# A change to a kernel

A Trainium2 kernel in raw Bass. Each change is traced through the code before it is run; then its result is given, and at the end why.

## The inputs

From the reference program:

~~~python
D_MODEL = 1024
BATCH = 1
SEQ = 256
DEPTH = 2
HEAD_DIM = 64
A_HEADS = D_MODEL // (4 * HEAD_DIM)
A_VDIM = 2 * HEAD_DIM
B_HEADS = D_MODEL // (2 * HEAD_DIM)
C_HEADS = D_MODEL // HEAD_DIM
Q_BLOCK = 128
N_GROUPS = 4
EXPERTS_PER_GROUP = 4
N_EXPERTS = N_GROUPS * EXPERTS_PER_GROUP
TOP_K = 2
D_EXPERT = D_MODEL
MOE_BLOCK = 128
EPS = 1e-6
N_EVEN = (DEPTH + 1) // 2
N_ODD = DEPTH // 2
kernel_name = 'hybrid_diff_stickbreak_fox_hmoe'
_drawn_inputs = setup_inputs
def setup_inputs(seed: int = 0) -> dict:
    key = jax.random.key(seed)
    ks = iter(jax.random.split(key, 32))
    nrm = lambda shape, scale: jax.random.normal(next(ks), shape, jnp.float32) * scale
    gain = lambda shape: 1.0 + nrm(shape, 0.02)
    d = D_MODEL
    return {
        'x': nrm((BATCH, SEQ, d), 1.0),
        'norm_mix_g': gain((DEPTH, d)),
        'norm_ffn_g': gain((DEPTH, d)),
        'ab_w_in': nrm((N_EVEN, d, 3 * d), d ** -0.5),
        'a_q_gain': gain((N_EVEN, HEAD_DIM)),
        'a_k_gain': gain((N_EVEN, HEAD_DIM)),
        'a_lam_q1': nrm((N_EVEN, HEAD_DIM), 0.1),
        'a_lam_k1': nrm((N_EVEN, HEAD_DIM), 0.1),
        'a_lam_q2': nrm((N_EVEN, HEAD_DIM), 0.1),
        'a_lam_k2': nrm((N_EVEN, HEAD_DIM), 0.1),
        'a_subln_g': gain((N_EVEN, A_VDIM)),
        'ab_w_out': nrm((N_EVEN, d, d), d ** -0.5),
        'c_w_in': nrm((N_ODD, d, 3 * d + C_HEADS), d ** -0.5),
        'c_b_f': jax.random.uniform(next(ks), (N_ODD, C_HEADS), jnp.float32, 2.0, 5.0),
        'c_q_gain': gain((N_ODD, HEAD_DIM)),
        'c_k_gain': gain((N_ODD, HEAD_DIM)),
        'c_w_out': nrm((N_ODD, d, d), d ** -0.5),
        'moe_w_group': nrm((DEPTH, d, N_GROUPS), d ** -0.5),
        'moe_b_group': nrm((DEPTH, N_GROUPS), 0.01),
        'moe_w_router': nrm((DEPTH, d, N_EXPERTS), d ** -0.5),
        'moe_b_router': nrm((DEPTH, N_EXPERTS), 0.01),
        'moe_w_gate': nrm((DEPTH, N_EXPERTS, d, D_EXPERT), d ** -0.5),
        'moe_w_up': nrm((DEPTH, N_EXPERTS, d, D_EXPERT), d ** -0.5),
        'moe_w_down': nrm((DEPTH, N_EXPERTS, D_EXPERT, d), D_EXPERT ** -0.5),
    }
def setup_inputs(seed=0):
    import zlib
    import numpy as np
    out = dict(_drawn_inputs(seed))
    spreads = {}
    factors = {'a_lam_k2': 3.506,
     'c_q_gain': 8.0,
     'c_k_gain': 5.213,
     'moe_b_group': 4.358,
     'moe_b_router': 5.781}
    for name, (base, spread) in spreads.items():
        noise = np.random.default_rng([zlib.crc32(name.encode()), seed]).standard_normal(out[name].shape)
        drawn = base * np.exp(spread * noise) if base else spread * noise
        out[name] = __import__('jax').numpy.asarray(drawn.astype(out[name].dtype))
    for name, factor in factors.items():
        out[name] = (out[name] * factor).astype(out[name].dtype)
    return out
~~~

## The kernel

This version passes the check below. Parts that the changes do not touch are left out, as marked.

~~~python
import math
from contextlib import ExitStack
# ... lines 3 to 8 stand in the diff
ACT = mybir.ActivationFunctionType
AX_X = mybir.AxisListType.X
P = 128
D = 1024
T = 256
NT = T // P
NC = D // P
HALF = D // 2
SUB = NC // 2
COLS = 512
UNITS = 6
UNIT = SUB * D
HD = 64
A_HEADS, B_HEADS, C_HEADS = 4, 8, 16
JOBS = 8
N_GROUPS, PER_GROUP = 4, 4
N_EXPERTS = N_GROUPS * PER_GROUP
NR = N_GROUPS + N_EXPERTS
RING = 8
# ... lines 28 to 40 left out
PLAN = [EVEN_UNITS, ODD_UNITS]
class LayerSignals:
    def __init__(self, nc, ctx, layer):
        def sem(name):
            return ctx.enter_context(nc.semaphore(f"{name}_{layer}"))
        self.squares_summed = sem("squares_summed")
        self.rsq_in = sem("rsq_in")
        self.rsq_guess = sem("rsq_guess")
# ... lines 49 to 54 stand in the diff
        self.sumsq_psum = sem("sumsq_psum")
        self.root_done = sem("root_done")
# ... lines 57 to 63 left out
        self.pt_act = sem("pt_act")
        self.o_psum = sem("o_psum")
# ... lines 66 to 79 stand in the diff
        self.xt_ready = sem("xt_ready")
        self.gate_exp = sem("gate_exp")
# ... lines 82 to 93 left out
        self.unit_loaded = [sem(f"unit_loaded{u}") for u in range(RING)]
        self.unit_used = [sem(f"unit_used{u}") for u in range(RING)]
# ... lines 96 to 101 left out
        else:
            self.pt_dve = sem("pt_dve")
            self.forget_psum = sem("forget_psum")
            self.forget_abs = sem("forget_abs")
            self.forget_ln = sem("forget_ln")
            self.cum_ready = sem("cum_ready")
def trunk(nc, x, norm_mix_g, norm_ffn_g, ab_w_in, a_q_gain, a_k_gain, a_lam_q1, a_lam_k1, a_lam_q2,
          a_lam_k2, a_subln_g, ab_w_out, c_w_in, c_b_f, c_q_gain, c_k_gain, c_w_out, moe_w_group,
          moe_b_group, moe_w_router, moe_b_router, moe_w_gate, moe_w_up, moe_w_down, out):
    with ExitStack() as ctx:
        def sb(name, shape, dt=F32):
# ... lines 113 to 124 stand in the diff
        probs = sb("probs", [P, 4, SW])
        pT = sb("pT", [P, 4, SW])
        pT_flat = pT[:, :, :].rearrange("p a b -> p (a b)")
        squares = [pT_flat[:, COLS * i:COLS * (i + 1)] for i in range(2)]
# ... lines 129 to 151 left out
        lam_s = sb("lam_s", [P, 4])
        neg_lam = sb("neg_lam", [P, 1])
        wf3 = sb("wf3", [P, NC, 96])
        b_f = sb("b_f", [96, 1])
# ... lines 156 to 165 left out
        forget = [probs_flat[0:96, T * i:T * (i + 1)] for i in range(5)]
# ... lines 167 to 171 left out
        rt = v_flat[:, 64:64 + 14 * NT * 4].rearrange("p (k t n) -> p k t n", k=14, t=NT)
        picked = v_flat[:, 192:224].rearrange("p (t g e) -> p t g e", t=NT, g=N_GROUPS)
        chosen_f = v_flat[:, 224:256].rearrange("p (t e) -> p t e", t=NT)
        weight_of = v_flat[:, 256:256 + NT * (ROUNDS * N_EXPERTS + 1)].rearrange("p (t e) -> p t e", t=NT)
        chosen_bf = sb("chosen_bf", [P, NT, N_EXPERTS], BF16)
# ... lines 177 to 189 left out
        bank = [ctx.enter_context(nc.psum_tensor(f"bank{i}", [P, COLS], F32)) for i in range(8)]
        ACC, GATE, UP, Y, MISC = bank[0:4], bank[4], bank[5], bank[6], bank[7]
        O_BANK, SUM_BANK = bank[6], bank[7]
# ... lines 193 to 200 left out
        forget_loaded = sem("forget_loaded")
        forget_zeroed = sem("forget_zeroed")
        tables_made = sem("tables_made")
        lam_sums = sem("lam_sums")
# ... lines 205 to 210 stand in the diff
        CONSTS = 16
        GAINS, PARAMS = 16 * 8, 16 * 13
        ROUTER, FORGET, WIN = 16 * 12, 16 * 9, 16 * 2
        w_in = [ab_w_in[0], c_w_in[0]]
        w_out = [ab_w_out[0], c_w_out[0]]
        norm_steps = [sum(2 for k, _ in units if k == "norm") for units in PLAN]
        SUBLN = 4
        def is_b(layer, job):
            return layer == 0 and job >= A_HEADS
# ... lines 220 to 228 stand in the diff
            names = ("mix", "qk", "sub", "ffn") if layer == 0 else ("mix", "qk", "ffn")
            return names.index(which) + 1
        def place(k, u):
            return (UNITS * k + u) % RING, (UNITS * k + u) // RING
        def turns(quad, k):
            return quad * QUAD + k
        def used(s, quad, k, u):
            slot, lap = place(k, u)
# ... lines 237 to 248 left out
        def _(sp):
            for t in range(NT):
                sp.dma_start(x_sb[:, t, :], x[0, t * P:(t + 1) * P, :]).then_inc(x_loaded, 16)
            def load(dst, src, signal):
                sp.dma_start(dst, src).then_inc(signal, 16)
            def load_win(layer, u):
                for h in range(2):
                    sp.dma_start(win_view(u)[:, SUB * h:SUB * (h + 1), :],
# ... lines 257 to 268 stand in the diff
                        load(dst[:, i, SUB * h:SUB * (h + 1)],
                             g[i].rearrange("(h p s) -> h p s", h=2, s=SUB)[h], gains_loaded)
            for u in range(UNITS):
                load_win(0, u)
            for i, (q, k) in enumerate(((a_q_gain, a_k_gain), (c_q_gain, c_k_gain))):
                for j, g in enumerate((q, k)):
                    for m in range(2):
                        load(g_qk[HD * m:HD * (m + 1), i, j:j + 1],
                             g[0].rearrange("(p a) -> p a", a=1), params_loaded)
# ... lines 278 to 284 stand in the diff
                for w, c, n in ((moe_w_group, 0, N_GROUPS), (moe_w_router, N_GROUPS, N_EXPERTS)):
                    for h in range(2):
                        load(w_rt[:, i, SUB * h:SUB * (h + 1), c:c + n], rows(w[i])[h],
                             router_loaded)
            sp.wait_ge(forget_zeroed, 2)
            for g in range(3):
                load(b_f[32 * g:32 * g + C_HEADS, :], c_b_f[0].rearrange("(p a) -> p a", a=1),
                     forget_loaded)
                for h in range(2):
                    load(wf3[:, SUB * h:SUB * (h + 1), 32 * g:32 * g + C_HEADS],
                         rows(c_w_in[0])[h, :, :, 3 * D:3 * D + C_HEADS], forget_loaded)
            for layer in range(LAYERS):
                s = layers[layer]
# ... lines 298 to 305 stand in the diff
                sp.wait_ge(s.slots_ready, 1)
                last_quad = sp.value_load(last_quads[0:1, layer:layer + 1],
                                          min_val=N_EXPERTS // QUAD - 1,
                                          max_val=ROUNDS * N_EXPERTS // QUAD - 1)
                with sp.Fori(0, last_quad) as quad:
                    first = (quad & (N_EXPERTS // QUAD - 1)) * QUAD
                    for i in range(LAPS * RING):
                        k, u = (RING + i) // UNITS, (RING + i) % UNITS
                        sp.wait_ge(s.unit_used[i % RING], quad * LAPS + (i // RING + 1))
# ... lines 315 to 320 left out
                for i in range((LAPS - 1) * RING):
                    k, u = (RING + i) // UNITS, (RING + i) % UNITS
                    sp.wait_ge(s.unit_used[i % RING], last_quad * LAPS + (i // RING + 1))
                    load_unit(layer, i % RING, u, N_EXPERTS - QUAD + k)
                if layer + 1 < LAYERS:
                    for u in range(UNITS):
                        sp.wait_ge(s.unit_used[u], last_quad * LAPS + LAPS)
                        load_win(layer + 1, u)
            for q in range(4):
                sp.wait_ge(layers[-1].moe_out, q + 1)
                t, h = q // 2, q % 2
                sp.dma_start(out[0, t * P:(t + 1) * P, HALF * h:HALF * (h + 1)],
                             x_sb[:, t, HALF * h:HALF * (h + 1)]).then_inc(out_stored, 16)
            sp.wait_ge(out_stored, 64)
        @block.gpsimd
        def _(pool):
            steps = [0]
            def own(ins):
                steps[0] += 1
                ins.then_inc(pool_step, 1)
                pool.wait_ge(pool_step, steps[0])
# ... lines 342 to 385 left out
            for g in range(3):
                part = sel_head[32 * g:32 * (g + 1), :]
# ... lines 388 to 392 left out
        def _(act):
            act.preload_act_table_set("natural_log_exp_and_others")
            steps = [0]
            def own(ins):
                steps[0] += 1
                ins.then_inc(act_step, 1)
                act.wait_ge(act_step, steps[0])
# ... lines 400 to 405 stand in the diff
                act.activation(root_y[0:r, 0:c], root_ln[0:r, 0:c], ACT.Exp, scale=-0.5
                               ).then_inc(s.rsq_guess, 1)
            def slots_free(layer, j):
                s = layers[layer]
# ... lines 410 to 413 left out
            def exponentials(layer, j):
                s = layers[layer]
                for m in range(2):
                    slot = 2 * (j % 2) + m
                    if is_b(layer, j):
# ... lines 419 to 426 left out
                        act.activation(z, z, ACT.Ln, bias=1.0).then_inc(s.b_ln, 1)
# ... lines 428 to 432 left out
                    for i in range(NT):
                        k = 2 * m + i
                        last = act.activation(probs[:, slot, map_cols(i)], b[:, map_cols(i)], ACT.Exp,
                                              bias=nmax[:, j % 2, k:k + 1],
                                              accum_out=rsum[:, j % 2, k:k + 1])
                    last.then_inc(s.exp_done, 1)
            def second(layer, j):
                s = layers[layer]
                if is_b(layer, j):
                    slots_free(layer, j)
                    for m in range(2):
                        slot = 2 * (j % 2) + m
# ... lines 445 to 451 left out
                act.activation(pT[:, 2 * (j % 2), :], bank[0][:, 0:SW], ACT.Copy).then_inc(s.pt_act, 1)
            def output(layer, j):
                s = layers[layer]
                act.wait_ge(s.o_psum, j + 1)
                act.activation(oT[:, j, :], O_BANK[:, 0:T], ACT.Copy).then_inc(s.o_ready, 1)
# ... lines 457 to 460 left out
            for layer in range(LAYERS):
                s = layers[layer]
                for t in range(NT):
                    if layer == 0:
                        act.wait_ge(x_loaded, 16 * NT)
                    else:
# ... lines 467 to 475 stand in the diff
                            act.wait_ge(s.sumsq_psum, done - 1)
                        c = first + 2 * (j % 2)
                        act.activation(squares[done % 2],
                                       qkT[:, c:c + 2, :].rearrange("p a b -> p (a b)"), ACT.Square
                                       ).then_inc(s.squared, 1)
                        done += 1
                root_guess(s, roots_before(layer, "qk"), 32, T)
# ... lines 483 to 492 stand in the diff
                    if i < JOBS:
# ... lines 494 to 498 left out
                for t in range(NT):
# ... lines 500 to 509 stand in the diff
                                          max_val=ROUNDS * N_EXPERTS // QUAD - 1)
                with act.Fori(0, last_quad + 1) as quad:
                    for k in range(QUAD):
                        act.wait_ge(*used(s, quad, k, 1))
                        act.activation(gate_e, GATE[:, :], ACT.Exp, scale=-1.0).then_inc(s.gate_exp, 1)
                        act.wait_ge(s.giveT_psum, turns(quad, k + 1))
                        act.activation(giveT, GATE[:, 0:T], ACT.Copy).then_inc(s.giveT_ready, 1)
                        act.wait_ge(*used(s, quad, k, 5))
                        act.activation(y_sb, Y[:, :], ACT.Copy).then_inc(s.y_ready, 1)
        @block.vector
        def _(dve):
            steps = [0]
            def own(ins):
                steps[0] += 1
                ins.then_inc(dve_step, 1)
                dve.wait_ge(dve_step, steps[0])
            ts, tt, stt = nc.vector.tensor_scalar, nc.vector.tensor_tensor, nc.vector.scalar_tensor_tensor
            def root(s, n, src, r, c, count):
                xs, ys, tmp = root_x[0:r, 0:c], root_y[0:r, 0:c], root_t[0:r, 0:c]
                ts(xs, src, 1.0 / count, EPS, ALU.mult, ALU.add).then_inc(s.rsq_in, 1)
# ... lines 530 to 533 left out
            def normalise(layer, which, table):
# ... lines 535 to 543 left out
                for g in range(4):
                    t, h = g // 2, g % 2
                    dve.wait_ge(s.ht_psum, 4 * n + g + 1)
                    tt(hT[:, SUB * h:SUB * (h + 1), P * t:P * (t + 1)],
                       bank[2 + g][:, :].rearrange("p (c t) -> p c t", c=SUB),
                       gains(table, layer, h, P), ALU.mult).then_inc(s.ht_ready, 1)
            def make_tables():
# ... lines 551 to 557 left out
                nc.vector.tensor_reduce(lam_s[:, 0:2], lam_prod, AX_X, ALU.add).then_inc(lam_sums, 1)
# ... lines 559 to 562 left out
                dve.wait_ge(lam_exp, 1)
                own(tt(neg_lam[:, :], lam_s[:, 3:4], lam_s[:, 2:3], ALU.subtract))
                own(ts(neg_lam[:, :], neg_lam[:, :], -LAM_INIT, None, ALU.add))
            def first(layer, j):
# ... lines 567 to 569 left out
                for m in range(2):
                    slot = 2 * (j % 2) + m
# ... lines 572 to 578 left out
            def second(layer, j):
                s = layers[layer]
                slot = 2 * (j % 2)
# ... lines 582 to 610 left out
            def third(layer, j):
                s = layers[layer]
                if layer == 0:
                    return
                dve.wait_ge(s.t_psum, maps_before(layer, j) + 2)
# ... lines 616 to 626 stand in the diff
                own(nc.vector.tensor_tensor_scan(z, ones_bf[0:96, 0:1].to_broadcast([96, T]), lf, 0.0,
                                                 ALU.mult, ALU.add))
                own(nc.vector.tensor_copy(cum[0][:, :], z))
                own(tt(z, z, cum[0][:, :], ALU.subtract))
                own(nc.vector.tensor_copy(cum[1][:, :], z))
                own(tt(z, z, cum[1][:, :], ALU.subtract))
                own(nc.vector.tensor_copy(cum[2][:, :], z))
                for g in range(3):
                    r = slice(32 * g, 32 * (g + 1))
                    nc.vector.tensor_copy(cum_pos[r, :], cum[g][r, :])
                    last = ts(cum_neg[r, :], cum[g][r, :], -1.0, None, ALU.mult)
                last.then_inc(s.cum_ready, 1)
            def first_of(row_max, values, out_ap):
                own(tt(rt[:, 3], values, spread(row_max, [P, NT, 4]), ALU.is_equal))
                d = desc4[:, :].rearrange("p (a k) -> p a k", a=1).to_broadcast([P, NT, 4])
                own(tt(rt[:, 4], rt[:, 3], d, ALU.mult))
                own(nc.vector.tensor_reduce(rt[:, 5, :, 0:1], rt[:, 4], AX_X, ALU.max))
                own(tt(out_ap, d, spread(rt[:, 5, :, 0:1], [P, NT, 4]), ALU.is_equal))
# ... lines 645 to 658 stand in the diff
                for t in range(NT):
                    last = tt(picked[:, t], experts[:, t], in_group[:, t], ALU.mult)
                own(last)
                own(reduce(rt[:, 7], picked[:, :, :, :].rearrange("p t g e -> p t e g"), AX_X, ALU.add))
                own(reduce(rt[:, 8, :, 0:1], rt[:, 7], AX_X, ALU.max))
                first_of(rt[:, 8, :, 0:1], rt[:, 7], rt[:, 9])
                own(stt(rt[:, 10], rt[:, 9], NEG, rt[:, 7], ALU.mult, ALU.add))
# ... lines 666 to 675 stand in the diff
                own(tt(rt[:, 3], rt[:, 9], spread(rt[:, 13, :, 2:3], [P, NT, 4]), ALU.mult))
                own(tt(rt[:, 4], rt[:, 11], spread(rt[:, 13, :, 3:4], [P, NT, 4]), ALU.mult))
                own(tt(rt[:, 3], rt[:, 3], rt[:, 4], ALU.add))
                own(tt(rt[:, 4], rt[:, 9], rt[:, 11], ALU.add))
                for t in range(NT):
                    def over_groups(value):
                        return value[:, t:t + 1, :].to_broadcast([P, N_GROUPS, PER_GROUP])
                    tt(chosen_f[:, t].rearrange("p (g e) -> p g e", g=N_GROUPS), in_group[:, t],
                       over_groups(rt[:, 4]), ALU.mult)
# ... lines 685 to 696 stand in the diff
                for r in range(ROUNDS):
                    last = ts(slot_of[:, :, N_EXPERTS * r:N_EXPERTS * (r + 1)],
# ... lines 699 to 706 left out
            own(nc.vector.memset(wf3[:, :, :], 0.0))
            nc.vector.memset(b_f[:, :], 0.0).then_inc(forget_zeroed, 1)
            nc.vector.memset(slot_of[:, :, ROUNDS * N_EXPERTS:], -1.0).then_inc(forget_zeroed, 1)
# ... lines 710 to 719 stand in the diff
                    else:
                        c = at + 2 * (j % 2)
                        dst = qkT[:, c:c + 2, :].rearrange("p a b -> p (a b)")
                    if kind == "scaled":
                        ts(dst, bank[j % 2][:, :], SCALE, None, ALU.mult).then_inc(s.proj_out, 1)
                    else:
                        nc.vector.tensor_copy(dst, bank[j % 2][:, :]).then_inc(s.proj_out, 1)
                    if j == norm_steps[layer]:
                        dve.wait_ge(s.sumsq_psum, norm_steps[layer])
# ... lines 729 to 733 left out
                    if j >= first_spread:
                        for g in range(applied, min(spreads, applied + 4)):
                            dve.wait_ge(s.root_spread, g + 1)
                            is_k = 1 if 2 * g >= spreads else 0
                            q2 = qkT[:, 2 * g:2 * g + 2, :].rearrange("p a b -> p (a b)")
# ... lines 739 to 746 stand in the diff
                        root(s, roots_before(layer, "sub"), SUM_BANK[0:32, 0:T], 32, T, P
                             ).then_inc(s.root_done, 1)
# ... lines 749 to 762 left out
                for q in range(4):
                    dve.wait_ge(s.out_psum, q + 1)
                    xq = x_sb[:, q // 2, HALF * (q % 2):HALF * (q % 2 + 1)]
                    tt(xq, bank[2 + q][:, :], xq, ALU.add).then_inc(s.x_mixed, 1)
# ... lines 767 to 795 left out
                with dve.Fori(0, last_quad + 1) as quad:
                    for k in range(QUAD):
                        make_take(turns(quad, k + 1))
                        dve.wait_ge(s.gate_exp, turns(quad, k + 1))
                        ts(sig, gate_e, 1.0, None, ALU.add).then_inc(s.gate_plus, 1)
# ... lines 801 to 803 left out
                        tt(sig, GATE[:, :], sig, ALU.mult).then_inc(s.gate_act, 1)
                        dve.wait_ge(s.gate_act, turns(quad, k + 1))
                        dve.wait_ge(*used(s, quad, k, 3))
                        tt(hid, UP[:, :], sig, ALU.mult).then_inc(s.hid_ready, 1)
# ... lines 808 to 819 left out
        def _(pe):
            mm = nc.tensor.matmul
            def tokens_across(s, n):
                for g in range(4):
# ... lines 824 to 828 left out
                    last.then_inc(s.ht_psum, 1)
            def scores(layer, j):
# ... lines 831 to 838 left out
                if is_b(layer, j):
# ... lines 840 to 843 left out
                    for m in range(2):
                        r = slice(HD * m, HD * (m + 1))
                        mm(banks[m][:, T:SW], qkT[r, ck, P:T], qkT[r, cq, P:T], start=False,
                           stop=False, skip_group_check=True).then_inc(s.scores_psum, 1)
                    return
                for m in range(2):
                    if layer == 0:
                        mm(banks[m][:, 0:SW], ident_bf[:, :], bias_a[:, j, :], start=True, stop=False,
                           skip_group_check=True)
                        continue
                    mm(banks[m][:, 0:SW], ident_bf[:, :], mask_causal[:, :], start=True, stop=False,
                       skip_group_check=True)
                    head = sel_head[:, 2 * j + m:2 * j + m + 1]
                    for i in range(NT):
# ... lines 858 to 860 left out
                        mm(banks[m][:, map_cols(i)], cum_pos[:, P * i:P * (i + 1)],
                           head.to_broadcast([96, keys]), start=False, stop=False,
                           skip_group_check=True)
                for i in range(NT):
                    for m in range(2):
                        r = slice(HD * m, HD * (m + 1))
                        last = mm(banks[m][:, map_cols(i)], qkT[r, cq, P * i:P * (i + 1)],
                                  qkT[r, ck, 0:P * (i + 1)], start=False, stop=(i == NT - 1),
                                  skip_group_check=True)
                        if i == NT - 1:
                            last.then_inc(s.scores_psum, 1)
            def across(layer, j):
                s = layers[layer]
                n = maps_before(layer, j)
                for m in range(maps_before(layer, j + 1) - n):
                    slot = 2 * (j % 2) + m
                    pe.wait_ge(s.p_ready, n + m + 1)
                    if is_b(layer, j):
                        b, soft = bank[2 + slot], pT[:, slot, :]
                        mm(b[:, 0:SW], neg_from[:, :], soft, start=False, stop=False,
                           skip_group_check=True)
                        mm(b[:, P:T], neg_ones[:, :], soft[:, T:SW], start=False, stop=False,
                           skip_group_check=True)
                        mm(b[:, 0:SW], ident_bf[:, :], mask_strict[:, :], start=False, stop=True,
                           skip_group_check=True).then_inc(s.t_psum, 1)
# ... lines 886 to 892 left out
            def weighted_values(layer, j):
# ... lines 894 to 903 left out
                slot = 2 * (j % 2)
                if layer == 0 and j < A_HEADS:
                    heads = [(slice(0, P), P * j, P)]
                else:
                    at = HALF + P * (j - A_HEADS) if layer == 0 else P * j
# ... lines 909 to 920 left out
            for layer in range(LAYERS):
# ... lines 922 to 927 stand in the diff
                        if g >= 4:
# ... lines 929 to 935 left out
                        last.then_inc(s.root_spread, 1)
# ... lines 937 to 959 stand in the diff
                        for half in range(2):
                            c = 2 * (j - 1) + half
                            last = mm(SUM_BANK[0:32, 0:T], slide[:, 30 - 2 * c:62 - 2 * c],
# ... lines 963 to 965 left out
                    if j >= STEPS - 2:
                        if j == STEPS - 2:
                            pe.wait_ge(s.root_done, 1)
                        upto = min(normed, spreads + 4)
# ... lines 970 to 980 stand in the diff
                pe.wait_ge(s.root_applied, normed)
# ... lines 982 to 991 left out
                if layer == 0:
                    pe.wait_ge(s.root_done, 2)
                    for g in range(2):
                        for c in range(2):
                            h = 2 * g + c
                            last = mm(bank[g][:, T * c:T * (c + 1)],
                                      ident[0:32, h:h + 1].to_broadcast([32, P]), root_y[0:32, :],
# ... lines 999 to 1012 stand in the diff
                pe.wait_ge(s.ht_ready, 8)
                if layer == 0:
                    pe.wait_ge(router_loaded, ROUTER)
                for i in range(NT):
# ... lines 1017 to 1035 stand in the diff
                        k = c % SUB
                        for t in range(NT):
                            last = mm(b[:, P * k:P * (k + 1)], by_chunk(t, c // SUB, k),
                                      take[:, t, :], start=(t == 0), stop=(t == NT - 1))
                    last.then_inc(s.gathered, 1)
                def two_halves(b, left, quad, turn, units):
                    for h, u in enumerate(units):
                        slot, lap = place(turn, u)
                        pe.wait_ge(s.unit_loaded[slot], quad * (LAPS * 16)
# ... lines 1045 to 1050 left out
                        last.then_inc(s.unit_used[slot], 1)
# ... lines 1052 to 1057 left out
                with pe.Fori(0, last_quad + 1) as quad:
                    for k in range(QUAD):
# ... lines 1060 to 1074 left out
                        for c in range(SUB):
                            part = hid.rearrange("p (q s) -> p s q", s=SUB)[:, c, :]
# ... lines 1077 to 1083 left out
                        for t in range(NT):
                            for half in range(2):
                                r = slice(SLOTS * half, SLOTS * (half + 1))
                                last = mm(ACC[2 * t + half][:, :], giveT[r, P * t:P * (t + 1)],
                                          y_sb[r, :], start=False, stop=False,
                                          skip_group_check=True)
# ... lines 1090 to 1094 left out
def kernel(**inputs):
# ... lines 1096 to 1100 left out
    for name in INPUTS:
        a = np.ascontiguousarray(inputs[name])
        arrays[f"in_{name}"] = a
        args.append(nc.dram_tensor(f"in_{name}", a.shape, mybir.dt.from_np(a.dtype),
                                   kind="ExternalInput").ap())
    args.append(nc.dram_tensor("out_0", (1, T, D), F32, kind="ExternalOutput").ap())
# ... lines 1107 to 1109 left out
~~~

## The check

Each version is built for the chip and then run in the instruction-level simulator with its race detector on. The run must end, and the outputs must be finite and agree with the reference within bounds. A version can fail by a data race, a semaphore race, a deadlock, NaN or inf, wrong values, a read of memory that it has not written, or a refusal by the build. The simulator fills memory that was never written with NaN and refuses most reads of bytes that still belong to an earlier tile.

## Change 1, to the kernel above

~~~diff
--- before.py
+++ after.py
@@ -3,6 +3,7 @@
 import concourse.bass as bass
 from concourse import mybir
 F32 = mybir.dt.float32
+F32R = mybir.dt.float32r
 BF16 = mybir.dt.bfloat16
 I32 = mybir.dt.int32
 ALU = mybir.AluOpType
@@ -49,6 +50,10 @@
         self.hn_ready = sem("hn_ready")
         self.ht_psum = sem("ht_psum")
         self.ht_ready = sem("ht_ready")
+        self.h_high = sem("h_high")
+        self.h_low = sem("h_low")
+        self.w_high = sem("w_high")
+        self.w_low = sem("w_low")
         self.proj_psum = sem("proj_psum")
         self.proj_out = sem("proj_out")
         self.squared = sem("squared")
@@ -66,14 +71,6 @@
         self.o_ready = sem("o_ready")
         self.out_psum = sem("out_psum")
         self.x_mixed = sem("x_mixed")
-        self.logits_psum = sem("logits_psum")
-        self.logits_ready = sem("logits_ready")
-        self.rt_shift = sem("rt_shift")
-        self.rt_exp = sem("rt_exp")
-        self.rt_gap = sem("rt_gap")
-        self.rt_gap_exp = sem("rt_gap_exp")
-        self.chosen = sem("chosen")
-        self.rank_psum = sem("rank_psum")
         self.slots_ready = sem("slots_ready")
         self.take_ready = sem("take_ready")
         self.gathered = sem("gathered")
@@ -113,12 +110,23 @@
             return ctx.enter_context(nc.sbuf_tensor(name, shape, dt))
         def sem(name):
             return ctx.enter_context(nc.semaphore(name))
-        ring = sb("ring", [P, RING, UNIT])
-        w_out_sb = ring[:, UNITS:RING, :].rearrange("p u (c n) -> p (u c) n", n=D)
+        def rounded(name, shape, at):
+            return nc.alloc_sbuf_tensor_at(name, shape, F32R, offset=at)
+        ring, ring_at = [], []
+        for slot in range(RING):
+            ring.append(sb(f"ring{slot}", [P, UNIT]))
+            ring_at.append(nc.sbuf_base - 4 * UNIT)
         x_sb = sb("x_sb", [P, NT, D])
         hn = sb("hn", [P, NT, D])
         oT = hn[:, :, :].rearrange("p a (b t) -> p (a b) t", t=T)
+        hn_at = nc.sbuf_base - 4 * NT * D
         hT = sb("hT", [P, NC, T])
+        hT_at = nc.sbuf_base - 4 * NC * T
+        h_high = rounded("h_high", [P, NC, T], hn_at)
+        h_low = rounded("h_low", [P, NC, T], hT_at)
+        w_low = [rounded(f"w_low{u}", [P, NC, COLS], ring_at[u]) for u in range(UNITS)]
+        w_high = [rounded(f"w_high{i}", [P, NC, COLS], ring_at[UNITS + i])
+                  for i in range(RING - UNITS)]
         o_squares = hT[:, 0:A_HEADS, :]
         qkT = sb("qkT", [P, 16, T])
         v_sb = sb("v_sb", [P, NT, D])
@@ -205,6 +213,13 @@
         lam_exp = sem("lam_exp")
         out_stored = sem("out_stored")
         wout_loaded = sem("wout_loaded")
+        logits_psum = sem("logits_psum")
+        rt_shift = sem("rt_shift")
+        rt_exp = sem("rt_exp")
+        rt_gap = sem("rt_gap")
+        rt_gap_exp = sem("rt_gap_exp")
+        chosen = sem("chosen")
+        rank_psum = sem("rank_psum")
         layers = []
         for i in range(LAYERS):
             layers.append(LayerSignals(nc, ctx, i))
@@ -220,9 +235,11 @@
         def rows(w):
             return w.rearrange("(h p s) n -> h p s n", h=2, s=SUB)
         def win_view(u):
-            return ring[:, u, :].rearrange("p (c n) -> p c n", c=NC)
+            return ring[u][:, :].rearrange("p (c n) -> p c n", c=NC)
+        def wout_view(h):
+            return ring[UNITS + h][:, :].rearrange("p (c n) -> p c n", n=D)
         def expert_rhs(u, s, half):
-            return ring[:, u, s * D + HALF * half:s * D + HALF * (half + 1)]
+            return ring[u][:, s * D + HALF * half:s * D + HALF * (half + 1)]
         def maps_before(layer, job):
             return job + max(0, job - A_HEADS) if layer == 0 else 2 * job
         def roots_before(layer, which):
@@ -257,12 +274,14 @@
                                  rows(w_in[layer])[h, :, :, COLS * u:COLS * (u + 1)]
                                  ).then_inc(layers[layer].unit_loaded[u], 16)
             def load_wout(layer):
-                sp.dma_start(w_out_sb[:, :, :], w_out[layer].rearrange("(c p) n -> p c n", p=P)
-                             ).then_inc(wout_loaded, 16)
+                for h in range(2):
+                    sp.dma_start(wout_view(h), w_out[layer].rearrange("(h c p) n -> h p c n", h=2,
+                                                                      p=P)[h]
+                                 ).then_inc(wout_loaded, 16)
             def load_unit(layer, slot, u, e):
                 w = (moe_w_gate, moe_w_up, moe_w_down)[u // 2][layer]
                 src = w[bass.ds(e, 1)].rearrange("e (h p s) n -> (e h) p (s n)", h=2, s=SUB)[u % 2]
-                sp.dma_start(ring[:, slot, :], src).then_inc(layers[layer].unit_loaded[slot], 16)
+                sp.dma_start(ring[slot][:, :], src).then_inc(layers[layer].unit_loaded[slot], 16)
             for i in range(LAYERS):
                 for g, dst in ((norm_mix_g, gain_mix), (norm_ffn_g, gain_ffn)):
                     for h in range(2):
@@ -278,7 +297,6 @@
             load(g_sub[:, :], a_subln_g[0].rearrange("(p a) -> p a", a=1), params_loaded)
             for j, g in enumerate((a_lam_q1, a_lam_k1, a_lam_q2, a_lam_k2)):
                 load(lam_in[:, j, :], g[0].partition_broadcast(P), params_loaded)
-            load_wout(0)
             for i in range(LAYERS):
                 load(b_rt[:, i, 0:N_GROUPS], moe_b_group[i].partition_broadcast(P), router_loaded)
                 load(b_rt[:, i, N_GROUPS:NR], moe_b_router[i].partition_broadcast(P), router_loaded)
@@ -298,8 +316,7 @@
                 for u in range(UNITS):
                     sp.wait_ge(s.proj_psum, 2 * u + 2)
                     load_unit(layer, u, u, 0)
-                if layer > 0:
-                    load_wout(layer)
+                load_wout(layer)
                 sp.wait_ge(s.out_psum, 4)
                 for slot in range(UNITS, RING):
                     load_unit(layer, slot, slot - UNITS, 1)
@@ -400,6 +417,14 @@
             def sum_squares(s, t):
                 act.activation(qk_flat[:, D * t:D * (t + 1)], x_sb[:, t, :], ACT.Square,
                                accum_out=ssq[:, t:t + 1]).then_inc(s.squares_summed, 1)
+            def weights_high(s, u):
+                act.wait_ge(s.unit_loaded[u], WIN)
+                if u >= 2:
+                    act.wait_ge(s.proj_psum, 2 * (u - 1))
+                for h in range(2):
+                    part = slice(SUB * h, SUB * (h + 1))
+                    act.activation(w_high[u % 2][:, part, :], win_view(u)[:, part, :],
+                                   ACT.Copy).then_inc(s.w_high, 1)
             def root_guess(s, n, r, c):
                 act.wait_ge(s.rsq_in, n)
                 own(act.activation(root_ln[0:r, 0:c], root_x[0:r, 0:c], ACT.Ln))
@@ -467,9 +492,23 @@
                         act.wait_ge(layers[layer - 1].moe_out, 4)
                     sum_squares(s, t)
                 root_guess(s, roots_before(layer, "mix"), P, NT)
+                weights_high(s, 0)
+                act.wait_ge(s.ht_psum, 4)
+                act.wait_ge(s.ht_ready, 4)
+                for h in range(2):
+                    part = slice(SUB * h, SUB * (h + 1))
+                    act.activation(h_high[:, part, :], hT[:, part, :], ACT.Copy
+                                   ).then_inc(s.h_high, 1)
                 done = 0
                 for j in range(STEPS):
                     kind, first = PLAN[layer][j // 2]
+                    if j % 2 == 0 and j // 2 + 1 < UNITS:
+                        weights_high(s, j // 2 + 1)
+                    if j == 0 and layer == 1:
+                        act.wait_ge(s.forget_abs, 1)
+                        own(act.activation(forget[2], forget[1], ACT.Exp, scale=-1.0))
+                        act.activation(forget[3], forget[2], ACT.Ln, bias=1.0
+                                       ).then_inc(s.forget_ln, 1)
                     if kind == "norm":
                         act.wait_ge(s.proj_out, j + 1)
                         if done >= 2:
@@ -483,10 +522,6 @@
                 if layer == 0:
                     act.wait_ge(lam_sums, 1)
                     act.activation(lam_s[:, 2:4], lam_s[:, 0:2], ACT.Exp).then_inc(lam_exp, 1)
-                if layer == 1:
-                    act.wait_ge(s.forget_abs, 1)
-                    own(act.activation(forget[2], forget[1], ACT.Exp, scale=-1.0))
-                    act.activation(forget[3], forget[2], ACT.Ln, bias=1.0).then_inc(s.forget_ln, 1)
                 for i in range(JOBS + 2):
                     if layer == 0 and i == SUBLN + 3:
                         root_guess(s, roots_before(layer, "sub"), 32, T)
@@ -500,10 +535,10 @@
                     act.wait_ge(s.x_mixed, 2 * (t + 1))
                     sum_squares(s, t)
                 root_guess(s, roots_before(layer, "ffn"), P, NT)
-                act.wait_ge(s.rt_shift, 1)
-                act.activation(rt[:, 2], rt[:, 1], ACT.Exp).then_inc(s.rt_exp, 1)
-                act.wait_ge(s.rt_gap, 1)
-                act.activation(rt[:, 12, :, 1:2], rt[:, 12, :, 0:1], ACT.Exp).then_inc(s.rt_gap_exp, 1)
+                act.wait_ge(rt_shift, layer + 1)
+                act.activation(rt[:, 2], rt[:, 1], ACT.Exp).then_inc(rt_exp, 1)
+                act.wait_ge(rt_gap, layer + 1)
+                act.activation(rt[:, 12, :, 1:2], rt[:, 12, :, 0:1], ACT.Exp).then_inc(rt_gap_exp, 1)
                 act.wait_ge(s.slots_ready, 1)
                 last_quad = act.value_load(last_quads[0:1, layer:layer + 1],
                                           min_val=N_EXPERTS // QUAD - 1,
@@ -616,11 +651,17 @@
                 if j >= 2:
                     dve.wait_ge(s.o_psum, j - 1)
                 nc.vector.tensor_copy(pT[:, 2 * (j % 2) + 1, :], bank[1][:, 0:SW]).then_inc(s.pt_dve, 1)
+            def weights_low(s, u):
+                for h in range(2):
+                    part = slice(SUB * h, SUB * (h + 1))
+                    dve.wait_ge(s.w_high, 2 * u + h + 1)
+                    tt(w_low[u][:, part, :], win_view(u)[:, part, :],
+                       w_high[u % 2][:, part, :].bitcast(F32), ALU.subtract).then_inc(s.w_low, 1)
             def forget_gate(s):
                 z, az, _, ln1, lf = forget
                 dve.wait_ge(s.forget_psum, 1)
                 dve.wait_ge(forget_loaded, FORGET)
-                own(ts(z, SUM_BANK[0:96, 0:T], b_f[:, :], None, ALU.add))
+                own(ts(z, O_BANK[0:96, 0:T], b_f[:, :], None, ALU.add))
                 stt(az, z, -1.0, z, ALU.mult, ALU.max).then_inc(s.forget_abs, 1)
                 dve.wait_ge(s.forget_ln, 1)
                 own(stt(lf, z, 0.0, ln1, ALU.min, ALU.subtract))
@@ -645,14 +686,14 @@
             def route(layer):
                 s = layers[layer]
                 reduce = nc.vector.tensor_reduce
-                dve.wait_ge(s.logits_psum, 1)
+                dve.wait_ge(logits_psum, layer + 1)
                 own(tt(lg[:, :, :], MISC[:, 0:NT * NR].rearrange("p (t n) -> p t n", t=NT),
                        b_rt[:, layer:layer + 1, :].to_broadcast([P, NT, NR]), ALU.add))
                 groups = lg[:, :, 0:N_GROUPS]
                 experts = lg[:, :, N_GROUPS:NR].rearrange("p t (g e) -> p t g e", g=N_GROUPS)
                 own(reduce(rt[:, 0, :, 0:1], groups, AX_X, ALU.max))
                 tt(rt[:, 1], groups, spread(rt[:, 0, :, 0:1], [P, NT, 4]), ALU.subtract
-                   ).then_inc(s.rt_shift, 1)
+                   ).then_inc(rt_shift, 1)
                 first_of(rt[:, 0, :, 0:1], groups, rt[:, 6])
                 in_group = rt[:, 6].rearrange("p t (g a) -> p t g a", a=1).to_broadcast(
                     [P, NT, N_GROUPS, PER_GROUP])
@@ -666,10 +707,10 @@
                 own(reduce(rt[:, 8, :, 1:2], rt[:, 10], AX_X, ALU.max))
                 first_of(rt[:, 8, :, 1:2], rt[:, 10], rt[:, 11])
                 tt(rt[:, 12, :, 0:1], rt[:, 8, :, 1:2], rt[:, 8, :, 0:1], ALU.subtract
-                   ).then_inc(s.rt_gap, 1)
-                dve.wait_ge(s.rt_exp, 1)
+                   ).then_inc(rt_gap, 1)
+                dve.wait_ge(rt_exp, layer + 1)
                 own(reduce(rt[:, 13, :, 0:1], rt[:, 2], AX_X, ALU.add))
-                dve.wait_ge(s.rt_gap_exp, 1)
+                dve.wait_ge(rt_gap_exp, layer + 1)
                 own(stt(rt[:, 13, :, 1:2], rt[:, 12, :, 1:2], 1.0, rt[:, 13, :, 0:1], ALU.add, ALU.mult))
                 own(nc.vector.reciprocal(rt[:, 13, :, 2:3], rt[:, 13, :, 1:2]))
                 own(tt(rt[:, 13, :, 3:4], rt[:, 13, :, 2:3], rt[:, 12, :, 1:2], ALU.mult))
@@ -685,12 +726,12 @@
                     last = tt(weight_of[:, t, 0:N_EXPERTS].rearrange("p (g e) -> p g e", g=N_GROUPS),
                               in_group[:, t], over_groups(rt[:, 3]), ALU.mult)
                 own(last)
-                nc.vector.tensor_copy(chosen_bf[:, :, :], chosen_f[:, :, :]).then_inc(s.chosen, 1)
+                nc.vector.tensor_copy(chosen_bf[:, :, :], chosen_f[:, :, :]).then_inc(chosen, 1)
                 for r in range(1, ROUNDS):
                     nc.vector.tensor_copy(weight_of[:, :, N_EXPERTS * r:N_EXPERTS * (r + 1)],
                                           weight_of[:, :, 0:N_EXPERTS])
                 nc.vector.tensor_copy(weight_of[:, :, ROUNDS * N_EXPERTS:], weight_of[:, :, 0:1])
-                dve.wait_ge(s.rank_psum, 1)
+                dve.wait_ge(rank_psum, layer + 1)
                 own(stt(picked[:, :, :, :].rearrange("p t g e -> p t (g e)"),
                         Y[:, 0:NT * N_EXPERTS].rearrange("p (t e) -> p t e", t=NT), 1.0,
                         chosen_f[:, :, :], ALU.add, ALU.mult))
@@ -710,10 +751,22 @@
             for layer in range(LAYERS):
                 s = layers[layer]
                 normalise(layer, "mix", gain_mix)
+                weights_low(s, 0)
+                if layer == 1:
+                    dve.wait_ge(s.forget_psum, 1)
+                for h in range(2):
+                    part = slice(SUB * h, SUB * (h + 1))
+                    dve.wait_ge(s.h_high, h + 1)
+                    tt(h_low[:, part, :], hT[:, part, :], h_high[:, part, :].bitcast(F32),
+                       ALU.subtract).then_inc(s.h_low, 1)
+                if layer == 1:
+                    forget_gate(s)
                 spreads = norm_steps[layer]
                 applied = 0
                 for j in range(STEPS):
                     kind, at = PLAN[layer][j // 2]
+                    if j % 2 == 0 and j // 2 + 1 < UNITS:
+                        weights_low(s, j // 2 + 1)
                     dve.wait_ge(s.proj_psum, j + 1)
                     if kind == "v":
                         dst = v_sb[:, j % 2, at:at + COLS]
@@ -739,8 +792,6 @@
                             stt(q2, q2, g_qk[:, layer, is_k:is_k + 1], bank[2 + g % 4][:, :],
                                 ALU.mult, ALU.mult).then_inc(s.root_applied, 1)
                             applied = g + 1
-                if layer == 1:
-                    forget_gate(s)
                 for i in range(JOBS + 2):
                     if layer == 0 and i == SUBLN + 3:
                         dve.wait_ge(s.o_sumsq, SUBLN)
@@ -922,6 +973,12 @@
                 s = layers[layer]
                 tokens_across(s, 0)
                 pe.wait_ge(s.ht_ready, 4)
+                if layer == 1:
+                    pe.wait_ge(forget_loaded, FORGET)
+                    for c in range(NC):
+                        last = mm(O_BANK[0:96, 0:T], wf3[:, c, :], hT[:, c, :], start=(c == 0),
+                                  stop=(c == NC - 1))
+                    last.then_inc(s.forget_psum, 1)
                 normed, spreads = norm_steps[layer], 0
                 def spread_roots(g0, g1):
                     for g in range(g0, g1):
@@ -937,23 +994,29 @@
                 for j in range(STEPS):
                     kind, at = PLAN[layer][j // 2]
                     u = j // 2
-                    if j % 2 == 0:
-                        pe.wait_ge(s.unit_loaded[u], WIN)
                     if j >= 2:
                         pe.wait_ge(s.proj_out, j - 1)
-                    w = win_view(u)
-                    if kind == "v":
-                        t = j % 2
-                        for c in range(NC):
-                            last = mm(bank[j % 2][:, :], hT[:, c, P * t:P * (t + 1)], w[:, c, :],
-                                      start=(c == 0), stop=(c == NC - 1))
-                    else:
-                        for half in range(2):
-                            col = P * (2 * (j % 2) + half)
+                    high, low = w_high[u % 2], w_low[u]
+                    pe.wait_ge(s.w_high, 2 * u + 2)
+                    pe.wait_ge(s.h_high, 2)
+                    for n, (w, x_part) in enumerate(((high, h_high), (low, h_high), (high, h_low))):
+                        if n == 1:
+                            pe.wait_ge(s.w_low, 2 * u + 2)
+                        if n == 2:
+                            pe.wait_ge(s.h_low, 2)
+                        for half in range(1 if kind == "v" else 2):
                             for c in range(NC):
+                                if kind == "v":
+                                    t = j % 2
+                                    last = mm(bank[j % 2][:, :], x_part[:, c, P * t:P * (t + 1)],
+                                              w[:, c, :], start=(n == 0 and c == 0),
+                                              stop=(n == 2 and c == NC - 1))
+                                    continue
+                                col = P * (2 * (j % 2) + half)
                                 last = mm(bank[j % 2][:, T * half:T * (half + 1)],
-                                          w[:, c, col:col + P], hT[:, c, :], start=(c == 0),
-                                          stop=(c == NC - 1))
+                                          w[:, c, col:col + P], x_part[:, c, :],
+                                          start=(n == 0 and half == 0 and c == 0),
+                                          stop=(n == 2 and c == NC - 1), skip_group_check=True)
                     last.then_inc(s.proj_psum, 1)
                     if 1 <= j <= normed:
                         pe.wait_ge(s.squared, j)
@@ -970,11 +1033,6 @@
                         spread_roots(spreads, upto)
                         spreads = upto
                 if layer == 1:
-                    pe.wait_ge(forget_loaded, FORGET)
-                    for c in range(NC):
-                        last = mm(SUM_BANK[0:96, 0:T], wf3[:, c, :], hT[:, c, :], start=(c == 0),
-                                  stop=(c == NC - 1))
-                    last.then_inc(s.forget_psum, 1)
                     pe.wait_ge(s.cum_ready, 1)
                 else:
                     pe.wait_ge(tables_made, A_HEADS)
@@ -999,14 +1057,14 @@
                                       start=True, stop=True)
                         last.then_inc(s.sub_spread, 1)
                     pe.wait_ge(s.sub_applied, 2)
-                pe.wait_ge(wout_loaded, 16 * (layer + 1))
+                pe.wait_ge(wout_loaded, 32 * (layer + 1))
                 pe.wait_ge(s.o_ready, JOBS)
                 pe.wait_ge(s.exp_done, 2 * JOBS)
                 for q in range(4):
                     t, h = q // 2, q % 2
                     for c in range(NC):
                         last = mm(bank[2 + q][:, :], oT[:, c, P * t:P * (t + 1)],
-                                  w_out_sb[:, c, HALF * h:HALF * (h + 1)], start=(c == 0),
+                                  wout_view(c // SUB)[:, c % SUB, HALF * h:HALF * (h + 1)], start=(c == 0),
                                   stop=(c == NC - 1))
                     last.then_inc(s.out_psum, 1)
                 tokens_across(s, 1)
@@ -1017,19 +1075,19 @@
                     for c in range(NC):
                         last = mm(MISC[:, NR * i:NR * (i + 1)], hT[:, c, P * i:P * (i + 1)],
                                   w_rt[:, layer, c, :], start=(c == 0), stop=(c == NC - 1))
-                last.then_inc(s.logits_psum, 1)
+                last.then_inc(logits_psum, 1)
                 for q in range(4):
                     last = mm(ACC[q][:, :], ident[:, :],
                               x_sb[:, q // 2, HALF * (q % 2):HALF * (q % 2 + 1)], start=True,
                               stop=False, skip_group_check=True)
-                pe.wait_ge(s.chosen, 1)
+                pe.wait_ge(chosen, layer + 1)
                 ranks = [(0, [(before_bf, 0)]), (1, [(ones_bf, 0), (before_bf, 1)]),
                          (2, [(ones_bf, 0), (ones_bf, 1)])]
                 for k, terms in ranks:
                     for n, (w, t) in enumerate(terms):
                         last = mm(Y[:, N_EXPERTS * k:N_EXPERTS * (k + 1)], w[:, :], chosen_bf[:, t, :],
                                   start=(n == 0), stop=(n == len(terms) - 1))
-                last.then_inc(s.rank_psum, 1)
+                last.then_inc(rank_psum, 1)
                 def gather():
                     for c in range(NC):
                         b = MISC if c < SUB else Y
~~~

### Trace

1. The diff, in order.
   - `F32R` is added.
   - Per-layer semaphores `h_high`, `h_low`, `w_high`, `w_low` are added. Eight router semaphores go, and seven return as kernel-wide ones.
   - The ring becomes eight tensors of 16 KiB per partition. F32R aliases are laid over them: `w_low[u]` on slots 0 to 5, `w_high` on slots 6 and 7, `h_high` on `hn`, `h_low` on `hT`.
   - `win_view`, `wout_view` and `expert_rhs` follow the new ring.
   - `load_wout` becomes two DMAs, issued after the six unit loads of each layer.
   - ScalarE: `weights_high` and the `h_high` copies are added, and the forget exponentials move to j = 0.
   - Router waits become `layer + 1`.
   - VectorE: `weights_low` and `h_low` are added, and `forget_gate` moves ahead of the projections and reads `O_BANK` (bank 6).
   - TensorE: forget matmuls move first, and each projection becomes three passes. The `unit_loaded` wait leaves TensorE. The output wait becomes 32 per layer.

2. Semaphore number and space. Per layer, four are added and eight removed; seven are added once. For two layers that is 8 - 16 + 7 = -1. The aliases take no new bytes, and the ring total stays at 8 x 16 KiB. Whether `nc.sbuf_base - 4 * UNIT` gives each slot's start depends on the allocator; the name and the subtraction fit an upward bump.

3. Does the output weight load still agree? `"(h c p) n -> h p c n"` puts chunk 4h + c in slot 6 + h, and the reader uses `wout_view(c // SUB)[:, c % SUB, ...]`. Two DMAs of 16 match `32 * (layer + 1)`. The load follows `sp.wait_ge(s.proj_psum, 12)`, after every read of `w_high`, so slots 6 and 7 are free. Closed.

4. Are slots 0 to 5 overwritten safely? `weights_high` waits `unit_loaded[u] >= WIN` (32) and ScalarE reads each half. VectorE waits `w_high >= 2u + h + 1` before writing `w_low[u]` in place over that half. TensorE waits `w_low >= 2u + 2`. The later expert load waits `proj_psum >= 2u + 2`. The removed TensorE wait is covered through ScalarE. Closed.

5. Are `h_high` and `h_low` safe over `hn` and `hT`? ScalarE waits `ht_psum >= 4`, so the transposes have read `hn`, and `ht_ready >= 4`, so `hT` is written. VectorE overwrites half h of `hT` only after `h_high >= h + 1`. In layer 1 it also waits `forget_psum`, which ends the plain reads of `hT`. `oT` on the same bytes is written after `o_psum`, later on TensorE than all projections, and matmuls complete in program order. Closed by `dve.wait_ge(s.forget_psum, 1)`.

6. Accumulation in one bank. For a non-v unit only the matmul with n = 0, half = 0, c = 0 has `start`. The Trainium skill's PSUM page says a start clears the written bits of the whole bank in the written quadrants, so the first write of the second half overwrites and later passes add. One start per step is therefore right, and the second half does not wipe the first.

7. Forget gate in layer 1. TensorE writes bank 6 and signals `forget_psum`. VectorE signals `forget_abs`, then waits `forget_ln`. ScalarE at j = 0 runs `weights_high(1)`, which for u = 1 has no `proj_psum` wait, then waits `forget_abs` and gives `forget_ln`. No cycle here. The placement of the `cum` temporaries is left out.

8. Projection pipeline, first trips, layer 0. ScalarE does `weights_high(0)`, `h_high`, then at j = 0 `weights_high(1)`. TensorE runs j = 0 and 1 with unit 0. At j = 2 ScalarE runs `weights_high(2)`, which waits `proj_psum >= 2`; that is met. VectorE at j = 2 waits `w_high` 5 and 6, which now arrive. These trips run.

9. Middle trip: where does the query/key root sit? ScalarE calls `root_guess(s, roots_before(layer, "qk"), 32, T)` after the whole j loop. VectorE takes the sums at `if j == norm_steps[layer]:`. `EVEN_UNITS` is left out. In layer 0 only the A heads have query and key gains: 4 heads x 2 maps x 64 = 512 columns each, one unit for q and one for k. That makes `norm_steps[0]` = 4. The norm units lead, since TensorE matches step j with `s.squared` j.

   The lines after the `sumsq_psum` wait (729 to 733) and the tail of `root` are left out. But `root` publishes `rsq_in`, the guess comes back as `rsq_guess`, and its result increments `root_done`, as the "sub" call shows. So VectorE must hold for ScalarE's guess inside that call.

10. Can ScalarE reach that guess while VectorE holds? Counts in layer 0:
   - VectorE at j = 4 runs `weights_low(3)`, writes step 4 out (`proj_out` = 5), waits `sumsq_psum` 4, then holds for `rsq_guess`.
   - TensorE at j = 6 needs `proj_out >= 5`, `w_high >= 8` and `w_low >= 8`. All are met, since ScalarE made `w_high[1]` for unit 3 at its j = 4. `proj_psum` becomes 7.
   - TensorE at j = 7 needs `proj_out >= 6`. VectorE would give that at j = 5, which it has not entered.
   - ScalarE at j = 6 runs `weights_high(4)`, waiting `proj_psum >= 6`: met. At j = 8 it runs `weights_high(5)` with `act.wait_ge(s.proj_psum, 2 * (u - 1))`, that is 8. The value stays at 7.
   
   ScalarE waits for TensorE's step 7, TensorE waits for VectorE's step 5, and VectorE waits for ScalarE's guess behind the loop. The cycle closes. Before the change ScalarE did nothing in steps 4 to 11 of layer 0 and reached `root_guess` at once.

11. Does another increment free it? `proj_psum` rises only at the end of a TensorE step, and `rsq_guess` only in `root_guess`. SP's next wait is on `proj_psum` 8 as well. Nothing breaks the cycle. In layer 1 the norm steps number 8, and VectorE would hold at j = 8 when `proj_psum` 8 has already been reached, so that layer alone would pass.

12. Remaining places. The router semaphores are incremented once per layer and waited at `layer + 1`, and the layers are separated by `moe_out`, so the counts agree. The `bitcast(F32)` reads are of initialised bytes. The build's rules for F32R operands are not stated by the Trainium skill.

13. Weighing. The cycle of step 10 is met in layer 0 on every schedule, since each wait is an in-order engine's own wait. It rests on the left-out lines only for the place of the `rsq_guess` wait and for four leading norm steps, both fixed by the visible structure. No race or uninitialised read was found before it. A build refusal of the F32R aliases is a lesser possibility. The forecast is a deadlock during the layer 0 projections.

Verdict before the run: it deadlocks (chance of passing: 10 in 100).

### Result

The version deadlocked.

~~~text
DeadlockException: Deadlock detected!
simulate(): machine quiescent with 20 timeline(s) still parked — deadlock:
  core 0 I-1208: parked on SemWait { wait: SyncWait { sync_type: semaphore, id: 124, ant_name: Some("rsq_guess_0"), wait_mode: sem_ge_imm, wait_value: Some(2), wait_reg: None }, receive_overhead_ns: 7 }
  core 0 I-126: parked on SemWait { wait: SyncWait { sync_type: semaphore, id: 132, ant_name: Some("proj_psum_0"), wait_mode: sem_ge_imm, wait_value: Some(8), wait_reg: None }, receive_overhead_ns: 0 }
  core 0 I-2636: parked on SemWait { wait: SyncWait { sync_type: semaphore, id: 133, ant_name: Some("proj_out_0"), wait_mode: sem_ge_imm, wait_value: Some(6), wait_reg: None }, receive_overhead_ns: 12 }
  core 0 I-4915: parked on SemWait { wait: SyncWait { sync_type: semaphore, id: 96, ant_name: Some("barrier_Pool_Activation_PE_DVE_SP_gather"), wait_mode: sem_ge_imm, wait_value: Some(4), wait_reg: None }, receive_overhead_ns: 8 }
  core 0 I-699: parked on SemWait { wait: SyncWait { sync_type: semaphore, id: 132, ant_name: Some("proj_psum_0"), wait_mode: sem_ge_imm, wait_value: Some(8), wait_reg: None }, receive_overhead_ns: 8 }
[cut]
~~~

## Trying a fix

Step 10 found it: `rsq_guess_0` at 2 is VectorE's hold, `proj_out_0` at 6 TensorE's; both `proj_psum_0` waits at 8 fit ScalarE and SP. The guess must precede `weights_high(5)`. `make_tables`, likely called in the same loop, waits `lam_exp` likewise; that wait moves later.

~~~diff
--- before.py
+++ after.py
@@ -505,4 +505,6 @@
                     if j % 2 == 0 and j // 2 + 1 < UNITS:
                         weights_high(s, j // 2 + 1)
+                    if j == norm_steps[layer]:
+                        root_guess(s, roots_before(layer, "qk"), 32, T)
                     if j == 0 and layer == 1:
                         act.wait_ge(s.forget_abs, 1)
@@ -519,5 +521,4 @@
                                        ).then_inc(s.squared, 1)
                         done += 1
-                root_guess(s, roots_before(layer, "qk"), 32, T)
                 if layer == 0:
                     act.wait_ge(lam_sums, 1)
@@ -596,7 +597,4 @@
                     stt(bias_a[:, h, :], dist, -slope, mask_causal[:, :], ALU.mult, ALU.add
                         ).then_inc(tables_made, 1)
-                dve.wait_ge(lam_exp, 1)
-                own(tt(neg_lam[:, :], lam_s[:, 3:4], lam_s[:, 2:3], ALU.subtract))
-                own(ts(neg_lam[:, :], neg_lam[:, :], -LAM_INIT, None, ALU.add))
             def first(layer, j):
                 s = layers[layer]
@@ -794,4 +792,8 @@
                             applied = g + 1
                 for i in range(JOBS + 2):
+                    if layer == 0 and i == 1:
+                        dve.wait_ge(lam_exp, 1)
+                        own(tt(neg_lam[:, :], lam_s[:, 3:4], lam_s[:, 2:3], ALU.subtract))
+                        own(ts(neg_lam[:, :], neg_lam[:, :], -LAM_INIT, None, ALU.add))
                     if layer == 0 and i == SUBLN + 3:
                         dve.wait_ge(s.o_sumsq, SUBLN)
~~~

At j = 4 ScalarE has given `w_high` 8, so VectorE reaches `rsq_in` and gets its guess; steps 5 to 7 then bring `proj_psum` to 8. In layer 1 the guess follows `weights_high(5)` at j = 8. The new risk is `neg_lam`: its reader is left out, likely in `second`, first called at i = 1. A wrong value or a hidden race in the later phases is still possible; a pass is more likely. Chance of passing: 72 in 100.

The patched version passed the check.

The pass confirms that the early guess and the moved `neg_lam` lines agree with the check; the patched version was not run on a chip. The first two hunks cure the cycle. The last two rest on a guess at where `make_tables` is called, and no run shows whether they were needed. The change is kept, but ScalarE now holds units 4 and 5 of layer 0 behind the `rsq_in` of VectorE's root.

## Why change 1 failed

The deciding rule is that an engine's waits hold its later instructions. ScalarE's new waits in `weights_high` therefore stand in front of a guess issued after the loop.

In the passing kernel ScalarE had no wait in the steps after the norm steps, so it reached the guess at once. The same waits would hang a chip (not run).

The trace in hindsight. Step 10 decided it; it named the wait on `rsq_guess` without its value. Steps 9 and 10 inferred two things about left-out lines, the place of that wait and 4 norm steps in layer 0; the engines' parked waits fit both. The pass of the patched version settles in the simulator step 2's allocation doubt and step 12's doubt about F32R operands in the build. No run showed a second fault.

To carry over. When new per-step waits are added to one engine's loop, check whether work that stands after that loop is awaited by another engine inside the matching loop, and count the semaphores at that step.
